# A change to a kernel

A Trainium2 kernel in Tile. Each change is traced through the code before it is run; then its result is given, and at the end why.

## The inputs

From the reference program:

~~~python
D_MODEL = 1024
BATCH = 1
SEQ = 256
DEPTH = 2
HEAD_DIM = 64
Q_BLOCK = 128
ROPE_THETA = 10000.0
EPS = 1e-6
NSA_HEADS = 8
NSA_KV_GROUPS = 2
NSA_CMP_LEN = 32
NSA_CMP_STRIDE = 16
NSA_CMP_HIDDEN = 128
NSA_SEL_LEN = 64
NSA_SEL_TOPK = 16
NSA_WINDOW = 512
FORCE_SCORE = 1e9
NSA_WIDTH = NSA_HEADS * HEAD_DIM
NSA_KV_WIDTH = NSA_KV_GROUPS * HEAD_DIM
FOX_HEADS = 8
FOX_WIDTH = FOX_HEADS * HEAD_DIM
MEM_LEN = 256
MEM_HEADS = 4
MEM_HEAD_DIM = 128
MEM_WIDTH = MEM_HEADS * MEM_HEAD_DIM
N_BRANCH = 3
IN_SPLITS = (NSA_WIDTH, 6 * NSA_KV_WIDTH, 3 * NSA_HEADS, NSA_WIDTH,
             3 * FOX_WIDTH, FOX_HEADS, FOX_WIDTH,
             MEM_WIDTH, MEM_WIDTH,
             N_BRANCH * D_MODEL)
IN_WIDTH = sum(IN_SPLITS)
kernel_name = 'hybrid_nsa_fox_memory_block'
_drawn_inputs = setup_inputs
def setup_inputs(seed: int = 0) -> dict:
    key = jax.random.key(seed)
    ks = jax.random.split(key, 24)
    f32 = jnp.float32
    L = DEPTH
    def nrm(k, shape, scale):
        return jax.random.normal(k, shape, f32) * scale
    def gain(k, shape):
        return 1.0 + 0.05 * jax.random.normal(k, shape, f32)
    cmp_in = NSA_CMP_LEN * HEAD_DIM
    return {
        'x': nrm(ks[0], (BATCH, SEQ, D_MODEL), 1.0),
        'mem': nrm(ks[1], (BATCH, MEM_LEN, D_MODEL), 1.0),
        'norm_g': gain(ks[2], (L, D_MODEL)),
        'mem_norm_g': gain(ks[3], (L, D_MODEL)),
        'w_in': nrm(ks[4], (L, D_MODEL, IN_WIDTH), D_MODEL ** -0.5),
        'nsa_q_norm': gain(ks[5], (L, HEAD_DIM)),
        'nsa_k_norm': gain(ks[6], (L, 3, HEAD_DIM)),
        'cmp_pe_k': nrm(ks[7], (L, NSA_CMP_LEN, HEAD_DIM), 0.1),
        'cmp_w1_k': nrm(ks[8], (L, cmp_in, NSA_CMP_HIDDEN), cmp_in ** -0.5),
        'cmp_w2_k': nrm(ks[9], (L, NSA_CMP_HIDDEN, HEAD_DIM), NSA_CMP_HIDDEN ** -0.5),
        'cmp_pe_v': nrm(ks[10], (L, NSA_CMP_LEN, HEAD_DIM), 0.1),
        'cmp_w1_v': nrm(ks[11], (L, cmp_in, NSA_CMP_HIDDEN), cmp_in ** -0.5),
        'cmp_w2_v': nrm(ks[12], (L, NSA_CMP_HIDDEN, HEAD_DIM), NSA_CMP_HIDDEN ** -0.5),
        'fox_q_norm': gain(ks[13], (L, HEAD_DIM)),
        'fox_k_norm': gain(ks[14], (L, HEAD_DIM)),
        'fox_f_bias': jax.random.uniform(ks[15], (L, FOX_HEADS), f32, 1.0, 4.0),
        'mem_q_norm': gain(ks[16], (L, MEM_HEAD_DIM)),
        'mem_k_norm': gain(ks[17], (L, MEM_HEAD_DIM)),
        'w_mem_kv': nrm(ks[18], (L, D_MODEL, 2 * MEM_WIDTH), D_MODEL ** -0.5),
        'w_branch_a': nrm(ks[19], (L, NSA_WIDTH, D_MODEL), NSA_WIDTH ** -0.5),
        'w_branch_b': nrm(ks[20], (L, FOX_WIDTH, D_MODEL), FOX_WIDTH ** -0.5),
        'w_branch_m': nrm(ks[21], (L, MEM_WIDTH, D_MODEL), MEM_WIDTH ** -0.5),
        'w_out': nrm(ks[22], (L, D_MODEL, D_MODEL), D_MODEL ** -0.5),
    }
def setup_inputs(seed=0):
    import zlib
    import numpy as np
    out = dict(_drawn_inputs(seed))
    spreads = {}
    factors = {'norm_g': 3.022,
     'mem_norm_g': 8.0,
     'nsa_q_norm': 8.0,
     'nsa_k_norm': 8.0,
     'cmp_pe_k': 8.0,
     'cmp_pe_v': 4.378,
     'fox_q_norm': 8.0,
     'fox_k_norm': 8.0,
     'mem_q_norm': 8.0,
     'mem_k_norm': 8.0}
    for name, (base, spread) in spreads.items():
        noise = np.random.default_rng([zlib.crc32(name.encode()), seed]).standard_normal(out[name].shape)
        drawn = base * np.exp(spread * noise) if base else spread * noise
        out[name] = __import__('jax').numpy.asarray(drawn.astype(out[name].dtype))
    for name, factor in factors.items():
        out[name] = (out[name] * factor).astype(out[name].dtype)
    return out
~~~

## The kernel

This version passes the check below. Parts that the changes do not touch are left out, as marked.

~~~python
from contextlib import ExitStack
import numpy as np
import concourse.bass as bass
import concourse.tile as tile
from concourse import mybir
from concourse._compat import with_exitstack
F32 = mybir.dt.float32
F32R = mybir.dt.float32r
AF = mybir.ActivationFunctionType
ALU = mybir.AluOpType
AXX = mybir.AxisListType.X
D = 1024
T = 256
NT = 2
NEG = -1e30
EPS = 1e-6
C_Q, C_K1, C_K2, C_SA = 0, 512, 896, 1304
# ... lines 18 to 24 stand in the diff
    inv = (10000.0 ** (-np.arange(half, dtype=np.float32) / np.float32(half))).astype(np.float32)
    ang = np.arange(T, dtype=np.float32)[:, None] * inv[None, :]
    cos, sin = np.cos(ang).astype(np.float32), np.sin(ang).astype(np.float32)
    cos2 = np.concatenate([cos, cos], 1).reshape(NT, 128, 64).transpose(1, 0, 2)
    sin2 = np.concatenate([-sin, sin], 1).reshape(NT, 128, 64).transpose(1, 0, 2)
    ident = np.eye(128, dtype=np.float32)
    p = np.arange(128)
    ntri = -(p[:, None] <= p[None, :]).astype(np.float32)
    even = (p[:, None] == 2 * np.arange(64)[None, :]).astype(np.float32)
    odd = (p[:, None] == 2 * np.arange(64)[None, :] + 1).astype(np.float32)
    t = np.arange(T).reshape(NT, 128).T
    n = np.arange(15)
    cmask = np.where(16 * n[None, None, :] + 31 <= t[:, :, None], 0.0, NEG).astype(np.float32)
    bmask = 0.5 * (p[:, None] // 16 == np.arange(8)[None, :]).astype(np.float32)
    cm = np.where(p[None, :] <= p[:, None], 0.0, NEG).astype(np.float32)
    parts = [ident, cos2, sin2, ntri, even, odd, cmask, bmask, cm]
    cst = np.concatenate([a.reshape(128, -1) for a in parts], 1).astype(np.float32)
    return np.ascontiguousarray(cst)
def bcast(ap, parts, offset, n):
    return bass.AP(tensor=ap.tensor, offset=ap.offset + offset, ap=[[0, parts], [1, n]])
@with_exitstack
def hybrid_kernel(ctx: ExitStack, tc, I, cst_d, out_d):
    nc = tc.nc
    sb = ctx.enter_context(tc.tile_pool(name="sb", bufs=1))
    ps = ctx.enter_context(tc.tile_pool(name="ps", bufs=1, space=bass.MemoryType.PSUM))
    def S(shape, tag, bufs=1, dt=F32):
        return sb.tile(shape, dt, tag=tag, name=tag, bufs=bufs)
    def bank(tag, bufs):
        return lambda: ps.tile([128, 512], F32, tag=tag, name=tag, bufs=bufs)
    pmm, pS, pT, pO = bank("mm", 3), bank("S", 2), bank("T", 2), bank("O", 1)
    def T2():
        return S([128, 520], "t2", bufs=4)
    def SQ():
        return S([128, 512], "sq")
    def split_rows(w, c0, n):
        k = w.shape[0]
        return [[w[r:r + 256, c0:c0 + n]] for r in range(0, k, 256)]
# ... lines 62 to 68 stand in the diff
            for nm in ORDER:
                if nm == "K2":
                    out += [a + b for a, b in zip(split_rows(w, C_K2, 408), split_rows(w, C_F, 8))]
                elif nm == "SA":
                    out += [a + ["grd"] for a in split_rows(w, C_SA, 512)]
                elif nm == "FK":
                    for a, b in zip(split_rows(w, COL[nm], 512), cw):
                        out += [a, b]
                elif nm == "MG":
                    out += split_rows(w, C_MG, 512) + split_rows(w, C_MG + 512, 512)
                else:
                    out += split_rows(w, COL[nm], 384 if nm == "K1" else 512)
            for i, nm in enumerate("abm"):
                if i:
                    out += split_rows(w, C_MG + i * D, 512) + split_rows(w, C_MG + i * D + 512, 512)
                for n in (0, 512):
                    wb = I[f"w_branch_{nm}"][l]
                    if i == 0:
                        out += [[wb[g * 256 + r:g * 256 + r + 128, n:n + 512] for g in range(2)] for r in (0, 128)]
                    else:
                        out += split_rows(wb, n, 512)
            o0, o1 = split_rows(I["w_out"][l], 0, 512), split_rows(I["w_out"][l], 512, 512)
            out += o0[:2] + o1[:2] + o0[2:] + o1[2:]
            if l == 0:
                out += mkv(1)
        return out
    W = stream()
    loaded, parts = [], []
    RAW, LEAD = 4, 2
    gates = {}
    def gate(dst, src):
        nc.gpsimd.tensor_copy(dst[0:1, 0:1], src[0:1, 0:1])
    def load_w():
        if len(loaded) == len(W):
            return
        spec = [c for c in W[len(loaded)] if c != "grd"]
        raw = S([128, 1024], "wraw", bufs=RAW)
        if len(loaded) in gates:
            gate(raw, gates[len(loaded)])
        if spec[0].shape[0] == 128:
            v, n = raw.rearrange("p (k f) -> p k f", k=2), 512
            for g, c in enumerate(spec):
                nc.sync.dma_start(v[g * 64:(g + 1) * 64], c.rearrange("(k d) f -> d k f", d=64))
            loaded.append((v, n))
            return
        if spec[0].shape[0] == 1024:
            v, n = raw.rearrange("p (k f) -> p k f", k=8), 128
        else:
            v, n = raw.rearrange("p (k f) -> p k f", k=2), sum(c.shape[1] for c in spec)
        c0 = 0
        if not loaded:
            for j in range(2):
                nc.sync.dma_start(v[:, j], spec[0][j * 128:(j + 1) * 128])
            spec = []
            n = 512
        for c in spec:
            nc.sync.dma_start(v[:, :, c0:c0 + c.shape[1]], c.rearrange("(k p) f -> p k f", p=128))
            c0 += c.shape[1]
        loaded.append((v, n))
    def split_w():
# ... lines 129 to 132 left out
        wh = S([128, 1024], "whi", bufs=3, dt=F32R).rearrange("p (k f) -> p k f", k=k)
        wl = S([128, 1024], "wlo", bufs=3, dt=F32R).rearrange("p (k f) -> p k f", k=k)
        if "grd" in W[len(parts)]:
# ... lines 136 to 140 left out
            parts.append((wh, wl, n))
            return
        for j in (slice(0, 1), slice(1, 2)) if not parts else (slice(0, k),):
            nc.scalar.activation(wh[:, j, :n], v[:, j, :n], AF.Copy)
            nc.vector.tensor_tensor(wl[:, j, :n], v[:, j, :n], wh[:, j, :n].bitcast(F32), op=ALU.subtract)
        parts.append((wh, wl, n))
    used = [0]
    def next_w():
        q = used[0]
        used[0] += 1
        while len(parts) < min(q + 1 + LEAD, len(W)):
            while len(loaded) < min(len(parts) + RAW, len(W)) and len(loaded) <= len(parts):
                load_w()
# ... lines 154 to 157 left out
    within = []
    done_ = set()
    def later(d, fn):
        conts.append((clock[0] + d, fn))
# ... lines 162 to 166 left out
    def hand_out(left):
        for _ in range(-(-len(small) // left)):
            small.pop(0)()
    def put(*fns):
        def f():
            for fn in fns:
                fn()
        if lump[0]:
            f()
        else:
            small.append(f)
    def put_T(blocks, then):
        q = []
        def one(i, b):
            if i == 0:
                q.append(pT())
            b = b()
            nc.tensor.transpose(q[0][0:b.shape[1], i * 128:(i + 1) * 128], b, ident)
        for i, b in enumerate(blocks):
            put(lambda i=i, b=b: one(i, b), *([lambda: then(q[0])] if i == len(blocks) - 1 else []))
    def tick():
        flush()
        clock[0] += 1
        unit_step()
        due = [c for c in conts if c[0] <= clock[0]]
        conts[:] = [c for c in conts if c[0] > clock[0]]
        for _, fn in due:
            fn()
    def unit_step():
        t_, p_ = pipe
        pipe[1], pipe[0] = t_, None
        if units and done_.issuperset(units[0].deps):
            u_ = units.pop(0)
            u_.scores()
            pipe[0] = u_
        if p_:
            p_.product()
        if t_:
            t_.transpose()
    def mark(k):
        done_.add(k)
    def need(k):
        for _ in range(60):
            if k in done_:
                flush()
# ... lines 212 to 218 stand in the diff
            ts = slice(t * 128, (t + 1) * 128)
            o_ = pp[t][:, :n]
            for k in range(2):
                kg = g * 2 + k
                for i, (a, w_) in enumerate(((hi, wh), (lo, wh), (hi, wl))):
                    mi = nc.tensor.matmul(o_, a[:, kg, ts], w_[:, k, :n], start=(kg == 0 and i == 0),
                                          stop=(last and k == 1 and i == 2))
                    if small:
                        with tc.issue_after(mi.ins):
# ... lines 228 to 234 stand in the diff
    def gemm(act, kk, consume, between=None, bank=None):
        bank = bank or pmm
        pp = [bank(), bank()]
        for g in range(kk // 2):
            gemm_steps(act, pp, g, g == kk // 2 - 1, consume)
            if between:
                between(g)
    cst = S([128, cst_d.shape[1]], "cst")
    mrow0 = S([128, NT, D], "big")
    def mem_cols(mrow, g):
        cs = slice(g * 256, (g + 1) * 256)
        nc.sync.dma_start(mrow[:, :, cs], I["mem"][0].rearrange("(t p) d -> p t d", p=128)[:, :, cs])
    grow = [S([16, 128], "tm", bufs=2) for i in range(2)]
    for i, nm in enumerate(("mem_norm_g", "norm_g")):
        nc.scalar.dma_start(grow[i], I[nm].rearrange("l (k p) -> (l k) p", p=128))
    nc.gpsimd.memset(cst[:, 0:128], 1.0)
# ... lines 251 to 272 stand in the diff
    def take(n):
        off[0] += n
        return cst[:, off[0] - n:off[0]]
    ident = take(128)
    cos = take(128).rearrange("p (t d) -> p t d", t=2)
    sin = take(128).rearrange("p (t d) -> p t d", t=2)
    ntri = take(128)
    sel = [take(64), take(64)]
    cmask = take(30).rearrange("p (t n) -> p t n", t=2)
    bmask = take(8)
    cm = take(128)
    mhalf = S([128, 16], "mhalf")
    nc.gpsimd.memset(mhalf, -0.5)
    nones = ntri[:, 127:128].to_broadcast([128, 128])
    x = [S([128, D], f"x{t}") for t in range(NT)]
    gk = S([128, 32], "gk")
    def gain_cols(i):
        gp = pT()
        nc.tensor.transpose(gp[:, 0:16], grow[i], ident[0:16, 0:16])
        nc.vector.tensor_copy(gk[:, i * 16:i * 16 + 16], gp[:, 0:16])
    gain_cols(0)
    evq = [0]
    def evac(dst, src):
        evq[0] += 1
        if evq[0] % 2:
            nc.scalar.activation(dst, src, AF.Copy)
        else:
            nc.vector.tensor_copy(dst, src)
    def b3(ap, nh, w):
        return ap[:, :, None].to_broadcast([ap.shape[0], nh, w])
    def heads(p, n):
        return p.rearrange("p (h d) -> p h d", h=n)
    def rstd_of(ss, width, tag, scale=1.0):
        n = ss.shape[1]
        r = S([128, n], tag, bufs=4)
# ... lines 308 to 312 left out
    def ss_heads(src, nh, w, scale=1.0):
        sq = SQ()[:, :nh * w]
        ss = S([128, 8], "ss", bufs=6)[:, :nh]
        if nh <= 4:
            for h in range(nh):
                k = slice(h * w, (h + 1) * w)
# ... lines 319 to 329 left out
    def act_pair(kk, tag):
        return [S([128, kk * T], tag + hl, bufs=2, dt=F32R).rearrange("p (k t) -> p k t", k=kk) for hl in "hl"]
    def to_T(dst, src, t, k0, scale=1.0):
        hi, lo = dst[:2]
        ts = slice(t * 128, (t + 1) * 128)
        put_T([lambda k=k: src[:, k * 128:(k + 1) * 128] for k in range(4)],
              lambda q: split_evac(hi[:, k0:k0 + 4, ts], lo[:, k0:k0 + 4, ts], q.rearrange("p (k t) -> p k t", k=4), scale))
    ev = []
    def to_T_scaled(dst, src, g, gain, then=lambda: None):
        hi, lo = dst[:2]
        def out(q):
            for k in range(2):
                kg, s = g * 2 + k, q[:, k * 256:(k + 1) * 256]
                gc = gain[:, kg:kg + 1]
                ev[:] = [nc.scalar.activation(hi[:, kg, :], s, AF.Copy, scale=gc)]
                nc.vector.scalar_tensor_tensor(lo[:, kg, :], s, gc, hi[:, kg, :].bitcast(F32), op0=ALU.mult,
                                               op1=ALU.subtract)
            then()
        put_T([lambda k=k, t=t: src(t)[:, (g * 2 + k) * 128:(g * 2 + k + 1) * 128] for k in range(2) for t in range(NT)], out)
    def rope(dst, src, nh, Ct, St, eng=None):
        tmp = heads(T2()[:, :nh * 64], nh)
        nc.vector.tensor_tensor(dst, src, Ct, op=ALU.mult)
        nc.vector.tensor_tensor(tmp[:, :, 0:32], src[:, :, 32:64], St[:, :, 0:32], op=ALU.mult)
        nc.vector.tensor_tensor(tmp[:, :, 32:64], src[:, :, 0:32], St[:, :, 32:64], op=ALU.mult)
        (eng or nc.gpsimd).tensor_tensor(dst, dst, tmp, op=ALU.add)
    def tb(ap, nh):
        return ap[:, None, :].to_broadcast([128, nh, 64])
    def mem_load():
        mrow = S([128, NT, D], "big")
        for g in range(4):
            mem_cols(mrow, g)
        return mrow
    def mem_norm(l, mrow):
        mT = act_pair(8, "aT")
        for g in range(4):
            def f(g=g):
                to_T_scaled(mT, lambda t: mrow[:, t, :], g, gk[:, l * 8:l * 8 + 8],
                            lambda: mark("mem") if g == (3 if l else 0) else None)
            if l:
                later(1 + g, f)
            elif g:
# ... lines 371 to 377 stand in the diff
        with tc.issue_after(ev[0].ins):
            for t in range(NT):
                ss = S([128, 1], "ssx", bufs=4)
                nc.scalar.activation(S([128, D], "t4", bufs=2), mrow[:, t, :], AF.Square, accum_out=ss)
                res.append(rstd_of(ss, D, "rm"))
    def mem_kv(l, mT, rm):
        KT = [S([128, 4, T], f"mK{i}", dt=F32R) for i in range(2)]
        V = [S([128, NT, 512], f"mV{i}", dt=F32R) for i in range(2)]
        def on_k(t, p):
            ss = ss_heads(p, 4, 128, scale=rm[t])
            r = rstd_of(ss, 128, "rmk", rm[t])
            def s1():
                kn = T2()[:, :512]
                nc.vector.tensor_tensor(heads(kn, 4), heads(p, 4), b3(r, 4, 128), op=ALU.mult)
                def s2():
                    ts = slice(t * 128, (t + 1) * 128)
                    put_T([lambda h=h: kn[:, h * 128:(h + 1) * 128] for h in range(4)],
                          lambda q: split_evac(KT[0][:, :, ts], KT[1][:, :, ts], q.rearrange("p (h t) -> p h t", h=4)))
                later(1 + t, s2)
            later(1, s1)
# ... lines 398 to 405 stand in the diff
            self.left, self.done, self.O = n, done, None
        def add(self, cols, lhsT, rhs):
            def f():
                first = self.O is None
                if first:
                    self.O = pO()
                nc.tensor.matmul(self.O[0:lhsT.shape[1], cols], lhsT, rhs, start=first, stop=False,
                                 skip_group_check=True)
            put(f)
        def close(self):
            self.left -= 1
            if self.left == 0:
                add = small.pop()
                put(add, lambda: self.done(self.O))
    class Unit:
        fox = False
        def __init__(self, deps, score, groups, diag, gate, order, product):
            self.deps = deps
            self.score, self.groups, self.diag, self.gate, self.order, self.prod = score, groups, diag, gate, order, product
        def scores(self):
            box = []
            def bank():
                if not box:
                    box.append(pS())
                return box[0]
            self.score(bank)
            mm = small.pop()
            put(mm, lambda: self.softmax(box[0]))
        def softmax(self, sp):
            if self.diag:
                v = self.diag(sp)
                c_ = [128, v.shape[1], 128]
                nc.vector.tensor_tensor(v, v, cm[:, None, :].to_broadcast(c_), op=ALU.add)
            m = S([128, 4], "m", bufs=4)
            d = S([128, 4], "d", bufs=4)
            self.P = S([128, 512], "P", bufs=2)
            n = 0
            for o_, w, c in self.groups:
                nc.vector.tensor_reduce(m[:, n:n + c], heads(sp[:, o_:o_ + w * c], c), axis=AXX, op=ALU.max, negate=True)
                for i in range(c):
                    k = slice(o_ + i * w, o_ + (i + 1) * w)
                    nc.scalar.activation(self.P[:, k], sp[:, k], AF.Exp, bias=m[:, n:n + 1], accum_out=d[:, n:n + 1])
                    n += 1
            d = d[:, :n]
            nc.vector.reciprocal(d, d)
            if self.gate is not None:
                g = self.gate()
                dg = d if len(g.shape) == 2 else heads(d, g.shape[1])
                nc.vector.tensor_tensor(dg, dg, g, op=ALU.mult)
            n = 0
            for o_, w, c in self.groups:
                P3 = heads(self.P[:, o_:o_ + w * c], c)
                nc.gpsimd.tensor_tensor(P3, P3, b3(d[:, n:n + c], c, w), op=ALU.mult)
                n += c
        def transpose(self):
            w = 128 * len(self.order)
            def out(q):
                self.PT = [S([128, 512], tag, bufs=2, dt=F32R)[:, :w] for tag in ("PTh", "PTl")]
                split_evac(self.PT[0], self.PT[1], q[:, :w])
            put_T([lambda b=b: self.P[:, b * 128:(b + 1) * 128] for b in self.order], out)
        def product(self):
            self.prod(*self.PT)
    def fold(dst, O, rows, cols=slice(0, 512)):
        tm = S([128, 512], "tm", bufs=2)[0:64, :cols.stop - cols.start]
        nc.scalar.activation(tm, O[64:128, cols], AF.Copy)
        nc.vector.tensor_tensor(dst[rows], O[0:64, cols], tm, op=ALU.add)
    kc2 = S([128, 2, 2, 16], "kcT", dt=F32R)
    nc.gpsimd.memset(kc2.bitcast(F32), 0.0)
    kcT = [kc2[:, :, i, :] for i in range(2)]
# ... lines 475 to 493 stand in the diff
                nc.sync.dma_start(cst[:, 128:], cst_d[:, 128:])
            nc.sync.dma_start(sm[:, 0:64], bcast(I["nsa_q_norm"], 128, l * 64, 64))
# ... lines 496 to 514 stand in the diff
        Ct = S([128, NT, 3, 64], "Ct")
        St = S([128, NT, 3, 64], "St")
        def tables():
            nc.gpsimd.tensor_tensor(fg, gcol[:, 0:1], gcol[:, 1:2], op=ALU.mult)
            nc.gpsimd.tensor_scalar(fg, fg, 0.125, None, op0=ALU.mult)
            nc.gpsimd.tensor_tensor(mg, gcol[:, 2:3], gcol[:, 3:4], op=ALU.mult)
            nc.gpsimd.tensor_scalar(mg, mg, 128.0 ** -0.5, None, op0=ALU.mult)
            for i, a in enumerate((0, 2, 3)):
                gv = g4[:, a, :]
                for t in range(NT):
# ... lines 525 to 531 stand in the diff
            for t in range(NT):
                ss = S([128, 1], "ssx", bufs=4)
                with tc.issue_after(ev[0].ins):
                    nc.scalar.activation(xn[t], x[t], AF.Square, accum_out=ss)
                r = rstd_of(ss, D, "rx")
                later(1 if l == 0 else 1 + t,
                      lambda t=t, r=r: nc.vector.tensor_scalar(xn[t], x[t], r, None, op0=ALU.mult))
            for g in range(4):
                later((1 if l == 0 else 3) + g, lambda g=g: to_T_scaled(hT, lambda t: xn[t], g, gk[:, 16 + l * 8:24 + l * 8]))
            later(4 if l == 0 else 6, lambda: mark(("h", l)))
        later(4 if l == 0 else 1, norm_x)
        need("mem")
        mKT, mV = mem_kv(l, mT, rm)
        done_.discard("mem")
        need(("h", l))
        lump[0] = False
        KH = S([128, 2, 2, T], "KH", dt=F32R)
        kcr = S([128, 512], "Vc").rearrange("p (t i g d) -> p t i g d", t=2, i=2, g=2)
        gat = S([128, NT, 8, 3], "gat")
        fz = S([128, NT, 8], "fz")
        def rope_k(t, p, i):
            r = rstd_of(ss_heads(p, 2, 64), 64, "rk")
            kr = heads(T2()[:, :128], 2)
            rope(kr, heads(p, 2), 2, tb(Ct[:, t, i, :], 2), tb(St[:, t, i, :], 2), nc.vector)
            def s1():
                nc.vector.tensor_tensor(kr, kr, b3(r, 2, 64), op=ALU.mult)
                def out(q):
                    ts = slice(t * 128, (t + 1) * 128)
                    for g in range(2):
                        gs, os_ = slice(g * 64, (g + 1) * 64), slice(64 - g * 64, 128 - g * 64)
                        nc.scalar.activation(KH[gs, g, i - 1, ts], q[gs, 0:128], AF.Copy)
                        nc.scalar.activation(KH[os_, g, i - 1, ts], q[gs, 0:128], AF.Copy)
                        nc.vector.tensor_tensor(KL[gs, g, i - 1, ts], q[gs, 0:128], KH[gs, g, i - 1, ts].bitcast(F32),
# ... lines 565 to 568 left out
                later(2 + t, s2)
            later(1, s1)
# ... lines 571 to 585 left out
        def run_k1():
            gemm(hT, 8, on_k1, bank=pS)
            later(5, lambda: compress_in(0))
            later(6, lambda: compress_in(1))
        Lhl = [S([128, 1024], tag, bufs=2, dt=F32R)[:, :960].rearrange("p (c n) -> p c n", c=16)
               for tag in ("oTh", "oTl")]
        def compress_in(i):
            q = []
            todo = [(g, t, a) for g in range(2) for t in range(NT) for a in range(2)]
            def one(g, t, a):
                if not q:
                    q.append(pT())
                nc.tensor.matmul(q[0][a * 64:(a + 1) * 64, g * 128 + t * 64:g * 128 + (t + 1) * 64],
                                 kcr[:, t, i, g, :], sel[a], start=True, stop=True)
            for j, gta in enumerate(todo):
                put(lambda gta=gta: one(*gta), *([lambda: compress_rows(i, q[0])] if j == len(todo) - 1 else []))
        def compress_rows(i, q):
            L = T2()[:, :480].rearrange("p (c g n) -> p c g n", c=16, g=2)
            for g in range(2):
                src = q[:, g * 128:(g + 1) * 128].rearrange("p (n c) -> p c n", c=8)
                for c8 in range(2):
                    cs = slice(c8 * 8, (c8 + 1) * 8)
# ... lines 608 to 613 left out
            later(1, s1)
        def run_k2():
            gemm(hT, 8, on_k2)
            later(1, forget)
        ncs = S([8, T], "ncs")
        def forget():
# ... lines 620 to 637 left out
            later(1, s1)
            def s2():
                cp = pT()
# ... lines 641 to 646 left out
            later(2, s2)
        QA = S([128, 2, 4, T], "big", dt=F32R)
        def on_q(t, p):
# ... lines 650 to 652 left out
            def s1():
# ... lines 654 to 657 left out
                def out(q):
                    q = q.rearrange("p (j t) -> p j t", j=4)
                    ts = slice(t * 128, (t + 1) * 128)
                    for g in range(2):
                        gs, os_ = slice(g * 64, (g + 1) * 64), slice(64 - g * 64, 128 - g * 64)
# ... lines 663 to 666 left out
                later(1 + t, lambda: put_T([lambda j=j: qp[:, j].rearrange("p g d -> p (g d)") for j in range(4)], out))
            later(1, s1)
        def run_q():
            gemm(hT, 8, on_q)
        def on_silu(dst):
            def f(_, p):
                th = SQ()[:, :512]
                nc.scalar.activation(th, p, AF.Tanh, scale=0.5)
                nc.vector.scalar_tensor_tensor(dst(_), th, 1.0, p, op0=ALU.add, op1=ALU.mult)
            return f
        def silu_path_T():
            sg = S([128, 4, T], "sg", bufs=2)
            hi, lo = hT
            pp = [pmm(), pmm()]
            for q in range(4):
                wh, wl, _ = next_w()
                for j in range(4):
                    o_ = pp[j // 2][:, (j % 2) * 256:(j % 2 + 1) * 256]
                    for k in range(2):
                        kg = q * 2 + k
                        ch, cl = [w_[:, k, j * 128:(j + 1) * 128] for w_ in (wh, wl)]
                        for i, (w_, a) in enumerate(((ch, hi), (ch, lo), (cl, hi))):
# ... lines 689 to 693 left out
                    if q == 3 and j % 2:
                        on_silu(lambda i: sg[:, 2 * i:2 * i + 2, :].rearrange("p j t -> p (j t)"))(j // 2, pp[j // 2])
# ... lines 696 to 698 left out
        def run_s(nm):
            sg_[nm] = silu_path_T()
            mark((nm, l))
        Vc = S([128, 512], "Vc").rearrange("p (r g d) -> p r g d", r=4, g=2)
        def compress_out(i, hp):
            ch = S([60, 128], "cmph")
            nc.scalar.activation(ch, hp[0:60, 0:128], AF.Copy)
            def s1():
                q = pT()
                nc.tensor.transpose(q[:, 0:60], ch, ident[0:60, 0:60])
                hs = S([128, 30], "cmphs", bufs=2)
                nc.vector.tensor_reduce(hs, q[:, 0:60].rearrange("p (a n) -> p n a", a=2), axis=AXX, op=ALU.add)
                th = S([128, 30], "cmpth", bufs=2)
                nc.scalar.activation(th, hs, AF.Tanh, scale=0.5)
                def s2():
                    if i == 0:
                        sT = S([128, 30], "sT")
                        nc.vector.scalar_tensor_tensor(sT, th, 1.0, hs, op0=ALU.add, op1=ALU.mult)
                        later(1, lambda: key(sT))
                    else:
# ... lines 719 to 722 left out
                        later(1, lambda: value(sT))
                later(1, s2)
            def key(sT):
                kp = pT()
# ... lines 727 to 733 left out
                def s4():
# ... lines 735 to 737 left out
                    def s5():
                        q2 = pT()
                        nc.tensor.transpose(q2[:, 0:30], kn.rearrange("p g d -> p (g d)"), ident[0:30, 0:30])
                        nc.scalar.activation(kcT[0][:, :, 0:15], heads(q2[:, 0:30], 2), AF.Copy)
                        for g in range(2):
                            gs = slice(g * 64, (g + 1) * 64)
# ... lines 744 to 746 left out
                    later(1, s5)
                later(1, s4)
            def value(sT):
                vp = pT()
# ... lines 751 to 754 left out
            later(1, s1)
        cbox = []
        def compress_step(j):
            i, half = divmod(j, 2)
            if half == 0:
                need(("L", l, i))
                cbox[:] = [pS()]
            hp = cbox[0]
            wh, wl, _ = next_w()
# ... lines 764 to 771 left out
        class Cmp:
# ... lines 773 to 776 left out
            def scores(self):
                box, ts = [], slice(self.t * 128, (self.t + 1) * 128)
                def one(g, r):
                    if not box:
                        box.append(pS()[:, 0:256].rearrange("p (h a n) -> p h a n", a=2, n=16))
# ... lines 782 to 807 left out
            def transpose(self):
                def out(q):
                    self.eT = S([128, 128], "eT")
                    evac(self.eT, q[:, 0:128])
                put_T([lambda: self.e.rearrange("p h n -> p (h n)")], out)
            def product(self):
                box = []
                def one(r):
                    if not box:
                        box.append(pO())
# ... lines 818 to 822 left out
        def nsa_units(t):
            ts = slice(t * 128, (t + 1) * 128)
            sw = S([128, 512], "o", bufs=2)
# ... lines 826 to 833 left out
            for g in range(2):
                gs = slice(g * 64, (g + 1) * 64)
                out = Out(2 if t == 0 else 4, lambda O, gs=gs: fold(sw, O, gs))
                for br in ((None,) if t == 0 else (0, 1)):
                    for r0 in (0, 2):
                        def score(sp, br=br, g=g, r0=r0, gs=gs):
# ... lines 840 to 843 left out
                            for j in range(2):
                                for k_ in (kh, kl):
                                    put(lambda j=j, k_=k_: nc.tensor.matmul(
                                        sp()[:, j * 256:(j + 1) * 256], QA[:, g, r0 + j, ts], k_,
                                        start=(j == 0 and k_ is kh), stop=(j == 1 and k_ is kl), skip_group_check=True))
                        def product(ph, pl, br=br, g=g, r0=r0, out=out):
                            cols = slice(r0 * 128, (r0 + 2) * 128)
                            for b in range(2):
                                v = VN[:, b, 0, g] if br is None else VN[:, br, b, g]
                                out.add(cols, v, ph[:, b * 256:(b + 1) * 256])
                                out.add(cols, v[:, 0:64], pl[:, b * 256:(b + 1) * 256])
# ... lines 855 to 861 left out
                        res.append(Unit(deps, score, *args, (0, 2, 1, 3), product))
            res.append(Cmp(t, done_c))
            return res
        fqT, fkT = [S([128, 8, T], n, bufs=2)[0:65] for n in ("aTh", "aTl")]
# ... lines 866 to 870 left out
        def on_fqk(dst, is_q):
            def f(t, p):
                r = rstd_of(ss_heads(p, 8, 64), 64, "rf")
                def s1():
                    z = T2()[:, :512]
                    nc.vector.tensor_tensor(heads(z, 8), heads(p, 8), b3(r, 8, 64), op=ALU.mult)
                    def out(q):
                        for e in range(2):
                            d = dst[0:64, e::2, t * 128:(t + 1) * 128]
                            es = slice(e * 64, (e + 1) * 64)
                            s = q[es].rearrange("p (j t) -> p j t", j=4)
                            if is_q:
                                nc.scalar.activation(d, s, AF.Copy, scale=fg[es])
                            else:
                                evac(d, s)
                        for h0 in (0, 4):
                            mark(("q" if is_q else "k", l, t, h0))
                    later(1 + t, lambda: put_T([lambda j=j: z[:, j * 128:(j + 1) * 128] for j in range(4)], out))
                later(1, s1)
            return f
        def merge_gate():
            th = [S([128, NT, 512], "t4", bufs=2) for n in range(2)]
            for n in range(2):
                gemm(hT, 8, lambda t, p: nc.scalar.activation(th[n][:, t], p, AF.Tanh, scale=0.5))
# ... lines 895 to 897 left out
        def branch(i, act, th, key):
            need(("oT" + key, l, 0))
            need(("oT" + key, l, 1))
            for n in range(2):
                def f(t, p, n=n):
                    uv, tn = u[:, t, n * 512:(n + 1) * 512], th[n][:, t]
                    if i == 0:
                        nc.vector.scalar_tensor_tensor(uv, tn, 1.0, p, op0=ALU.add, op1=ALU.mult)
                    else:
                        nc.vector.scalar_tensor_tensor(tn, tn, 1.0, p, op0=ALU.add, op1=ALU.mult)
                        nc.gpsimd.tensor_tensor(uv, uv, tn, op=ALU.add)
                    if i == 2:
                        later(2 if n == 0 else 1, lambda: to_T(uT, uv, t, n * 4, 0.5))
                gemm(act, 4, f)
        ob_ = act_pair(4, "oT")
        def fox_units():
            res = []
            for h0 in range(0, 8, 2):
                def done(O, h0=h0):
                    pr = S([128, 256], "pr")
                    for j in range(2):
                        fold(pr, O, slice(j * 64, (j + 1) * 64), slice(j * 256, (j + 1) * 256))
# ... lines 920 to 925 left out
                for h in (h0, h0 + 1):
# ... lines 927 to 931 left out
                    def product(ph, pl, h=h, out=out):
                        c = (h % 2) * 256
                        for kb in range(2):
                            cols, ks = slice(c + kb * 128, c + 256), slice(kb * 256, 256 + kb * 128)
                            out.add(cols, fV[:, kb, h, :], ph[:, ks])
                            out.add(cols, fV[:, kb, h, 0:64], pl[:, ks])
                        out.close()
                    res.append(Unit([(n_, l, t, h0 // 4 * 4) for n_ in "qk" for t in range(NT)] + [("fv", l), ("SB", l)], score, [(0, 128, 1), (128, 256, 1)],
# ... lines 940 to 943 left out
        def on_mq(t, p):
            r = rstd_of(ss_heads(p, 4, 128), 128, "rmk")
            def s1():
                z = T2()[:, :512]
                nc.vector.tensor_tensor(heads(z, 4), heads(p, 4), b3(r, 4, 128), op=ALU.mult)
                def out(q):
                    ts = slice(t * 128, (t + 1) * 128)
                    split_evac(mq[0][:, :, ts], mq[1][:, :, ts], q.rearrange("p (h t) -> p h t", h=4), mg)
                    mark(("mq", l, t))
                later(1 + t, lambda: put_T([lambda h=h: z[:, h * 128:(h + 1) * 128] for h in range(4)], out))
            later(1, s1)
        def run_mq():
            while any(u_.fox for u_ in units):
                tick()
            mq_ = S([128, 2, 4, T], "aTh", bufs=2, dt=F32R)
            mq[:] = [mq_[:, i] for i in range(2)]
            gemm(hT, 8, on_mq)
        om_ = act_pair(4, "oT")
        def mem_units():
            res = []
            for h0 in (0, 2):
# ... lines 965 to 971 left out
                for j in range(2):
                    h = h0 + j
                    def score(bank_, h=h):
                        for t in range(NT):
                            ts = slice(t * 128, (t + 1) * 128)
                            for i_, (a, b) in enumerate(((0, 0), (1, 0), (0, 1))):
# ... lines 978 to 980 left out
                    def product(ph, pl, h=h, j=j, out=out):
                        cols = slice(j * 256, (j + 1) * 256)
                        for b in range(2):
                            vh, vl = [v[:, b, h * 128:(h + 1) * 128] for v in mV]
                            bs = slice(b * 256, (b + 1) * 256)
                            out.add(cols, vh, ph[:, bs])
                            out.add(cols, vh, pl[:, bs])
                            out.add(cols, vl, ph[:, bs])
                        out.close()
                    res.append(Unit([("mq", l, 0), ("mq", l, 1), ("SM", l)], score, [(0, 256, 2)], None, None, (0, 2, 1, 3), product))
# ... lines 991 to 998 left out
        runs = dict(K1=run_k1, K2=run_k2, Q=run_q, MQ=run_mq,
                    FK=lambda: gemm(hT, 8, on_fqk(fkT, False), between=compress_step),
                    FQ=lambda: gemm(hT, 8, on_fqk(fqT, True)),
                    FV=lambda: (gemm(hT, 8, on_fv), mark(("fv", l))))
        for nm in ORDER:
            if nm == "MG":
                th = merge_gate()
            elif nm in runs:
                runs[nm]()
            else:
                run_s(nm)
# ... lines 1010 to 1015 left out
        pp = [[(pS if n else pmm)() for t in range(NT)] for n in range(2)]
        def on_out(n):
            def f(t, p):
                ns = slice(n * 512, (n + 1) * 512)
                nc.vector.tensor_tensor(x[t][:, ns], p, x[t][:, ns], op=ALU.add)
                if l == 1:
                    nc.sync.dma_start(out_d[0, t * 128:(t + 1) * 128, ns], x[t][:, ns])
            return f
        for n, g in ((0, 0), (0, 1), (1, 0), (1, 1), (0, 2), (0, 3), (1, 2), (1, 3)):
            gemm_steps(uT, pp[n], g, g == 3, on_out(n))
            if l == 0 and (n, g) == (1, 1):
                mrow = mem_load()
                box = []
                later(1, lambda: box.append(mem_norm(1, mrow)))
        if l == 0:
            mT = box[0]
    while conts or units or pipe[0] or pipe[1]:
        tick()
_INS = ['x', 'mem', 'norm_g', 'mem_norm_g', 'w_in', 'nsa_q_norm', 'nsa_k_norm',
        'cmp_pe_k', 'cmp_w1_k', 'cmp_w2_k', 'cmp_pe_v', 'cmp_w1_v', 'cmp_w2_v',
        'fox_q_norm', 'fox_k_norm', 'fox_f_bias', 'mem_q_norm', 'mem_k_norm', 'w_mem_kv',
# ... lines 1037 to 1052 left out
~~~

## The check

Each version is built for the chip and then run in the instruction-level simulator with its race detector on. The run must end, and the outputs must be finite and agree with the reference within bounds. A version can fail by a data race, a semaphore race, a deadlock, NaN or inf, wrong values, a read of memory that it has not written, or a refusal by the build. The simulator fills memory that was never written with NaN and refuses most reads of bytes that still belong to an earlier tile. Tile gives a tile its slot at its first write; tiles of one tag take their slots in the order in which the code first writes them, while other ready work may be reordered; a deadlock over slots is found when the kernel is built.

## Change 1, to the kernel above

~~~diff
--- before.py
+++ after.py
@@ -18,7 +18,7 @@
 C_FQ, C_FK, C_FV, C_F, C_SB = 1816, 2328, 2840, 3352, 3360
 C_MQ, C_SM, C_MG = 3872, 4384, 4896
 COL = dict(K1=C_K1, Q=C_Q, FQ=C_FQ, FK=C_FK, FV=C_FV, SB=C_SB, SM=C_SM, MQ=C_MQ)
-WARM = 4
+WARM = 5
 ORDER = "K2 K1 Q SA SB FK MG FQ FV SM MQ".split()
 def shape_constants():
     half = 32
@@ -62,7 +62,8 @@
     def stream():
         def mkv(l):
             return split_rows(I["w_mem_kv"][l], 0, 512) + split_rows(I["w_mem_kv"][l], 512, 512)
-        out = mkv(0)
+        k_, v_ = mkv(0)[:4], mkv(0)[4:]
+        out = [w for kv in zip(k_, v_) for w in kv]
         for l in range(2):
             w = I["w_in"][l]
             cw = [[I[f"cmp_w1_{nm}"][l][r:r + 1024, :]] for nm in ("k", "v") for r in (0, 1024)]
@@ -212,7 +213,7 @@
                 return
             tick()
         raise AssertionError(k)
-    def gemm_steps(act, pp, g, last, consume):
+    def gemm_steps(act, pp, g, last, consume, pinned=False):
         hi, lo = act[:2]
         wh, wl, n = next_w()
         for t in range(NT):
@@ -228,7 +229,7 @@
                             hand_out(12 - t * 6 - k * 3 - i)
             if last:
                 consume(t, o_)
-            if t == 0 and within:
+            if t == 0 and within and pinned:
                 with tc.issue_after(mi.ins):
                     within.pop(0)()
         tick()
@@ -251,22 +252,21 @@
     nc.gpsimd.affine_select(out=cst[:, 0:128], in_=cst[:, 0:128], pattern=[[-1, 128]], compare_op=ALU.is_equal,
                             fill=0.0, base=0, channel_multiplier=1)
     landed = lambda i: loaded[i][0].rearrange("p k f -> p (k f)")
-    gates[1] = mrow0[:, 0, 0:256]
     mem_cols(mrow0, 0)
     load_w()
+    gates[1] = mrow0[:, 0, 0:256]
+    load_w()
+    gate(mrow0[:, 0, 256:], landed(0)[:, 512:])
     mem_cols(mrow0, 1)
     load_w()
-    gate(mrow0[:, 0, 512:], mrow0[:, 0, 256:512])
-    gates[2] = mrow0[:, 0, 256:512]
+    gates[3] = landed(1)
+    load_w()
+    gate(mrow0[:, 0, 512:], landed(1))
     mem_cols(mrow0, 2)
-    load_w()
-    gate(mrow0[:, 0, 768:], landed(1))
-    gates[3] = landed(2)
-    mem_cols(mrow0, 3)
     zero = S([128, 512], "P", bufs=2, dt=F32R)
     nc.vector.memset(zero.bitcast(F32), 0.0)
     nc.scalar.activation(S([128, 1], "ssx", bufs=4), zero.bitcast(F32)[:, 0:1], AF.Copy)
-    zp = pS()
+    zp = pO()
     for _ in range(WARM):
         nc.tensor.matmul(zp, zero[:, 0:128], zero, start=True, stop=True)
     off = [0]
@@ -371,7 +371,7 @@
                 within.append(f if g < 3 else lambda f=f: (f(), gain_cols(1), mem_stats(mrow, rm)))
             else:
                 f()
-                for _ in range(2):
+                for _ in range(3):
                     tc.keep_in_program_order(nc.tensor.matmul(zp, zero[:, 0:128], zero, start=True, stop=True))
         return mT
     def mem_stats(mrow, res):
@@ -398,8 +398,14 @@
         def on_v(t, p):
             nc.scalar.activation(V[0][:, t], p, AF.Copy, scale=rm[t])
             nc.vector.scalar_tensor_tensor(V[1][:, t], p, rm[t], V[0][:, t].bitcast(F32), op0=ALU.mult, op1=ALU.subtract)
-        gemm(mT, 8, on_k)
-        gemm(mT, 8, on_v)
+        if l:
+            gemm(mT, 8, on_k)
+            gemm(mT, 8, on_v)
+            return KT, V
+        kb, vb = [pS(), pS()], [pmm(), pmm()]
+        for g in range(4):
+            gemm_steps(mT, kb, g, g == 3, on_k)
+            gemm_steps(mT, vb, g, g == 3, on_v, pinned=True)
         return KT, V
     class Out:
         def __init__(self, n, done):
@@ -475,19 +481,20 @@
     KL = S([128, 2, 2, T], "KL", dt=F32R)
     for g in range(2):
         nc.gpsimd.memset(KL[(1 - g) * 64:(2 - g) * 64, g].bitcast(F32), 0.0)
+    cols = S([128, 72], "cols")
     mT = mem_norm(0, mrow0)
     rm = []
+    gate(mrow0[:, 0, 768:], landed(2))
+    mem_cols(mrow0, 3)
     for t in range(NT):
-        gate(x[t], landed(2))
+        gate(x[t], landed(3))
         nc.sync.dma_start(x[t], I["x"][0, t * 128:(t + 1) * 128, :])
     for l in range(2):
         sm = S([128, 264], "smallp")
         g4 = sm[:, 0:256].rearrange("p (a d) -> p a d", a=4)
         fbias = sm[:, 256:264]
-        gcol = S([128, 4], "gcol")
-        nc.gpsimd.memset(gcol, 1.0)
-        col = lambda name: I[name][l:l + 1, :].rearrange("a p -> p a")
-        pe = S([128, 2, 16], "pe")
+        pe = cols[:, l * 36:l * 36 + 32].rearrange("p (i c) -> p i c", i=2)
+        gcol = cols[:, l * 36 + 32:l * 36 + 36]
         w2 = S([128, 2, 64], "w2")
         def small0():
             if l == 0:
@@ -496,19 +503,27 @@
             nc.sync.dma_start(sm[:, 64:256], bcast(I["nsa_k_norm"], 128, l * 192, 192))
             nc.sync.dma_start(fbias, bcast(I["fox_f_bias"], 128, l * 8, 8))
         def small1():
-            for e in range(2):
-                es = slice(e * 64, (e + 1) * 64)
-                nc.sync.dma_start(gcol[es, 0:1], col("fox_q_norm"))
-                nc.sync.dma_start(gcol[es, 1:2], col("fox_k_norm"))
-            nc.sync.dma_start(gcol[:, 2:3], col("mem_q_norm"))
-            nc.sync.dma_start(gcol[:, 3:4], col("mem_k_norm"))
+            rows = S([128, 128], "tm", bufs=2)[0:72]
+            for i in range(2):
+                for j, nm in enumerate(("k", "v")):
+                    nc.sync.dma_start(rows[i * 36 + j * 16:i * 36 + j * 16 + 16],
+                                      I[f"cmp_pe_{nm}"][i].rearrange("(c a) d -> c (a d)", a=2))
+                for j, nm in enumerate(("fox_q_norm", "fox_k_norm", "mem_q_norm", "mem_k_norm")):
+                    r_ = rows[i * 36 + 32 + j:i * 36 + 33 + j]
+                    for e in range(2 if j < 2 else 1):
+                        nc.sync.dma_start(r_[:, e * 64:e * 64 + 64] if j < 2 else r_, I[nm][i:i + 1, :])
+            def turn():
+                q = pT()
+                nc.tensor.transpose(q[:, 0:72], rows, ident[0:72, 0:72])
+                nc.vector.tensor_copy(cols, q[:, 0:72])
+            later(2, turn)
         def small2():
             for i, nm in enumerate(("k", "v")):
-                nc.sync.dma_start(pe[:, i, :], I[f"cmp_pe_{nm}"][l].rearrange("(c a) d -> (a d) c", a=2))
                 nc.sync.dma_start(w2[:, i, :], I[f"cmp_w2_{nm}"][l])
-        d0 = 3 if l == 0 else 0
+        d0 = 5 if l == 0 else 0
         later(d0, small0)
-        later(d0 + 1, small1)
+        if l == 0:
+            later(d0 + 1, small1)
         later(d0 + 2, small2)
         fg = S([128, 1], "fg")
         mg = S([128, 1], "mg")
@@ -525,7 +540,7 @@
                     nc.gpsimd.tensor_tensor(Ct[:, t, i, :], cos[:, t, :], gv, op=ALU.mult)
                     nc.gpsimd.tensor_tensor(St[:, t, i, 0:32], sin[:, t, 0:32], gv[:, 32:64], op=ALU.mult)
                     nc.gpsimd.tensor_tensor(St[:, t, i, 32:64], sin[:, t, 32:64], gv[:, 0:32], op=ALU.mult)
-        later(d0 + 2, tables)
+        later(d0 + (4 if l == 0 else 2), tables)
         hT = act_pair(8, "aT")
         def norm_x():
             xn = [S([128, D], "t4", bufs=2) for t in range(NT)]
~~~

### Trace

1. The diff, in order.
 - `WARM` 4 to 5: warm-up matmuls on `zp`.
 - `stream`: `mkv(0)` is interleaved K0, V0, K1, V1, ...
 - `gemm_steps` gains `pinned`; `within` is popped only with it.
 - Loads at start: gates 1 and 3, `mrow0` column groups, four `load_w` calls; `zp` moves from tag "S" to tag "O".
 - `mem_norm`: three keep-warm matmuls instead of two.
 - `mem_kv`: for l = 0, K in two `pS` banks and V in two `pmm` banks, alternating, V pinned.
 - New tile `cols` [128, 72]; `mrow0` group 3 is loaded after `mem_norm(0, ...)`; x is gated on `landed(3)`.
 - `pe` and `gcol` become slices of `cols`; `small1` loads rows into a "tm" tile and transposes them; `d0` 3 to 5; `tables` moves to `d0 + 4`.

2. Weight order. `split_rows(..., 0, 512)` over 1024 rows gives four pieces, so `k_` and `v_` hold four each. The steps are K g0, V g0, K g1, and so on, each calling `next_w()` once, so step 2g takes K piece g and step 2g+1 takes V piece g. Layer 1 keeps `mkv(1)` and two whole `gemm` calls. The orders agree.

3. Start loads. `load_w` runs for indices 0 to 3, and "wraw" has `RAW` = 4 slots, so none waits for a release. `gate(mrow0[:, 0, 256:], landed(0)[:, 512:])` reads element 512 of piece 0, which the j = 1 DMA writes. `landed(1)`, `landed(2)` and `landed(3)` exist when named. Group 3 of `mrow0` is loaded after `mem_norm(0, mrow0)`, but only g = 0 runs at once there; g = 3 sits in `within`. Its read therefore follows the DMA in the code.

4. PSUM. Can `zp` in the single "O" buffer block `pO()` later? The last `zp` access is the third keep-warm matmul in the g = 0 branch of `mem_norm(0)`; layer 1 takes `if l:`. The slot is released long before the first `Out.add`. `kb` takes both "S" banks, `vb` two of three "mm" banks, so K's and V's open groups are in different banks, and the Trainium skill's zero region (one whole bank per first matmul) does not let one clear the other.

5. `cols`. Each i gives 16 + 16 rows of `cmp_pe`, then four gain rows, 36 in all; two make 72. Each row is 128 wide: (a d) = 2 × 64, two 64-wide copies for the fox gains, and 128 for the mem gains. All of `rows` is written before the transpose. "tm" has two buffers, held by `grow[0]` and `grow[1]`; `rows` takes the slot of `grow[0]`, whose last read is `gain_cols(0)`. `small1` is due at clock 6, `turn` at 8, `tables` at 9, so `gcol` is written before `tables` reads it. `ident[0:72, 0:72]` is made at the start. This closes.

6. `within`, run by hand. `mem_norm(0)` appends f(1), f(2), then the lambda `(f(), gain_cols(1), mem_stats(mrow, rm))`. Previously the first three steps (K g0, g1, g2) popped them. Now only V steps do:
 - step 1 K g0: none
 - step 2 V g0: f(1)
 - step 3 K g1: none
 - step 4 V g1: f(2)
 - step 5 K g2: none
 - step 6 V g2: f(3), `gain_cols(1)`, `mem_stats`
 - step 7 K g3: `on_k`
 - step 8 V g3: `on_v`

 Each mT group is written in the code before the K step that reads it. `rm` is filled in step 6 and read in step 7. Those two uses are sound.

7. Who else depends on step 6? `gain_cols(1)` is the only printed writer of `gk[:, 16:32]`; `gain_cols(0)` writes `gk[:, 0:16]`. The reader is `later((1 if l == 0 else 3) + g, lambda g=g: to_T_scaled(hT, ..., gk[:, 16 + l * 8:24 + l * 8]))`, set by `norm_x`, itself set by `later(4 if l == 0 else 1, norm_x)`. Those lines did not move.
 With c the clock when `norm_x` is set: `need("mem")` finds the mark made by f(0), so it does not tick. Each `gemm_steps` ticks once at its end.
 - end of step 4: clock c+4, `norm_x` runs and sets the scaling of `xn` at c+5 and `to_T_scaled` g = 0..3 at c+5..c+8.
 - end of step 5: clock c+5, the `xn` scaling runs, then `to_T_scaled(hT, ..., g=0)` with `gk[:, 16:24]`.
 - inside step 6: `gain_cols(1)` writes `gk[:, 16:32]`.

 The read is in the code one step before the write. In the earlier version `gain_cols(1)` stood in step 3 and this read came at the end of step 5.

8. Could `put_T` delay the read past the write? `lump[0] = False` comes only after `need(("h", l))`; its initial value is left out. If set, `put` runs at once. If not, the four pieces go to `small`, and step 6 hands them out during its first matmuls (`hand_out(12 - ...)`, one each for four), before the pop that follows the t = 0 loop. Either way `nc.scalar.activation(hi[:, kg, :], s, AF.Copy, scale=gc)` is traced before the `tensor_copy` into `gk`. Dependencies follow code order, so the later write waits for the read.

9. What does that read return? `gk` has its slot from `gain_cols(0)`, and tag "gk" has this one tile, so columns 16 to 23 do not belong to an earlier tile in that slot. They were never written and hold the NaN fill. `scale=gc` for kg = 0 and 1 makes `hT` hi and lo NaN in those chunks, and every layer 0 product over `hT` inherits it. Group g = 1 comes at the end of step 6 and is correct; one group is enough.

10. Is there a slot deadlock at build, ahead of this? `norm_x` now writes both "t4" tiles (`xn`) before `mem_stats` asks for two more, also "t4" with `bufs=2`. `mem_stats` must wait for the last read of `xn`, the g = 3 transposes at c+8. `rm`, and with it `on_k` and `on_v`, waits too. Do the g = 3 transposes wait for `rm`? They need `xn`, "T" banks and earlier evacuations. The first "T" user that depends on `rm` is `s2` of `on_k`, also due at c+8 for t = 0, but appended after the g = 3 entry in `conts`, so its bank comes later. The K and V banks do not feed the transposes. With other ready work free to be reordered there is no cycle, only a long stall.

11. Weighing. The order fault in `gk[:, 16:24]` is certain on every schedule, because it is fixed by code order. The "t4" slot order costs time but closes no cycle in the printed lines. Weights, PSUM banks, gates and `cols` hold. The fault is at root a read of unwritten bytes, but no earlier tile owns them, so it should not be refused as a stale read; the fill makes it appear as NaN in `hT` and from there in the output. The forecast is a NaN failure, with the uninitialised-read label as the near alternative.

Verdict before the run: it produces NaN or inf (chance of passing: 4 in 100).

### Result

The version read memory that it had not written, or went out of bounds.

~~~text
RuntimeError: Attempt to read data for sbuf tensor gk_99 (id: 19) accessed memory that's uninitialized
~~~

## Trying a fix

Steps 7 and 9 of the trace found it: `gk_99` is the one `gk` tile, and columns 16 to 23 are read before `gain_cols(1)` in step 6. The repair needs that write before step 5 ends; f(2), popped in step 4, keeps it pinned to a V step.

~~~diff
--- before.py
+++ after.py
@@ -369,5 +369,5 @@
                 later(1 + g, f)
             elif g:
-                within.append(f if g < 3 else lambda f=f: (f(), gain_cols(1), mem_stats(mrow, rm)))
+                within.append(f if g < 2 else lambda f=f, g=g: (f(), gain_cols(1) if g == 2 else mem_stats(mrow, rm)))
             else:
                 f()
~~~

`gain_cols(1)` now stands in V g1, one step before the first `to_T_scaled(hT, ...)`, so all of `gk[:, 16:32]` is written first. It needs only `grow[1]`, `ident` and one more "T" bank, which its copy frees. `mem_stats` stays in V g2, before `on_k` reads `rm`. The run got past the build with the late "t4" order, so a slot deadlock is unlikely. A fault in `cols` or the moved loads could still show behind the first. Chance of passing: 85 in 100.

The patched version passed the check.

The run confirms that the order of `gk` is cured and that nothing behind it fails the check, on the simulator only, not on a chip. No order beyond the need is added and no part of the change is given up. The run does not test the `cols` hunk or the moved loads alone. The cause's "columns 16 to 23 are read before" is too wide: g = 0 reads columns 16 and 17, and g = 1 to 3 read after the write in step 6.

## Why change 1 failed

The rule that decides is that an activation whose `scale` is read from a tile needs an earlier write of those bytes. It comes from the code order and the message: Tile's dependencies follow the code, so a write traced later cannot serve the read.

In the earlier version the same entry ran in step 3, K g2, because every step popped `within`; that protected the read.

A chip would be harmed: by the code, chunks 0 and 1 of layer 0's `hT` would be scaled by whatever those bytes held. Not run.

The trace in hindsight. The cause was reached, but the predicted form was not: the run stopped at the read itself. Steps 6 and 7 decided it.

False: step 9, "makes `hT` hi and lo NaN", and step 11, "the fill makes it appear as NaN": the simulator refused the read as uninitialized, before any NaN was reported. Step 11's "order fault in `gk[:, 16:24]`" is too wide as well: only columns 16 and 17 are read before the write.

Step 7's `need("mem")` without a tick rests on the left-out initial value of `lump`; one extra tick would bring the reads one step earlier, so that g = 1 would read columns 18 and 19 before the write too. The patched write in step 4 would still come first. Step 10's "t4" doubt is settled for the build: the patched version keeps `mem_stats` in step 6 after `norm_x` and passes, so it has the same order without a deadlock.

To carry over. When a change makes a queue of deferred work pop less often, recount the step at which each entry now runs against the clock of every reader whose delay stayed fixed, and check side jobs bundled in the last entry, such as `gain_cols(1)`, separately.
